# A change to a kernel

A Trainium2 kernel in raw Bass. Each change is traced through the code before it is run; then its result is given, and at the end why.

## The inputs

From the reference program:

~~~python
D_MODEL = 1024
BATCH = 1
SEQ = 512
DEPTH = 1
CHUNK = 64
N_META = 16
N_HEADS = 8
HEAD_DIM = 64
V_HEAD_DIM = 2 * HEAD_DIM
ATT_QK = N_HEADS * 2 * HEAD_DIM
ATT_V = N_HEADS * V_HEAD_DIM
CONV_CH = D_MODEL
CONV_K = 31
D_FF = 2816
FFN_CONV_K = 3
QB = 128
NEG_INF = -1e30
IN_COLS = 2 * ATT_QK + ATT_V + 2 * CONV_CH + 2 * D_MODEL
DEPTH_2 = 2
EXPAND = 2
D_MIX = EXPAND * D_MODEL
D_CONV = D_MIX // 2
D_RET = D_MIX - D_CONV
CONV_GROUPS = 8
CONV_K_2 = 3
RET_HEADS = 8
RET_HEAD_DIM = D_RET // RET_HEADS
CHUNK_2 = 128
ROPE_BASE = 10000.0
NORM_EPS = 1e-6
IN_COLS_2 = 4 * D_CONV + 4 * D_RET
_drawn_inputs = setup_inputs
def setup_inputs(seed=0):
    out = dict(first_inputs(seed))
    for name, value in second_inputs(seed + 1).items():
        if name != "x":
            out[name + "_2"] = value
    return out
def setup_inputs(seed=0):
    import zlib
    import numpy as np
    out = dict(_drawn_inputs(seed))
    spreads = {}
    factors = {'conv_ln_b': 3.718}
    for name, (base, spread) in spreads.items():
        noise = np.random.default_rng([zlib.crc32(name.encode()), seed]).standard_normal(out[name].shape)
        drawn = base * np.exp(spread * noise) if base else spread * noise
        out[name] = __import__('jax').numpy.asarray(drawn.astype(out[name].dtype))
    for name, factor in factors.items():
        out[name] = (out[name] * factor).astype(out[name].dtype)
    return out
~~~

## The kernel

This version passes the check below. Parts that the changes do not touch are left out, as marked.

~~~python
import concourse.bass as bass
from concourse import mybir
from contextlib import ExitStack
class Signal:
    def __init__(self, sem, by=1):
        self.sem, self.by = sem, by
        self.n, self.at, self.known = 0, {}, None
    def begin(self):
        self.known, self.at, self.n = self.at, {}, 0
    def up(self, *step):
        self.n += self.by
        if step:
            self.here(*step)
        return self.sem, self.by
    def here(self, *step):
        assert step not in self.at, step
        self.at[step] = self.n
    def now(self):
        return self, self.n
# ... lines 20 to 23 left out
        self.eng, self.seen = eng, {}
    def wait_ge(self, *signals):
        high = {}
        for signal, value in filter(None, signals):
            high[signal] = max(high.get(signal, 0), value)
        for signal, value in high.items():
            if self.seen.get(signal, 0) < value:
                self.eng.wait_ge(signal.sem, value)
                self.seen[signal] = value
# ... lines 33 to 68 left out
):
    F = mybir.dt.float32
# ... lines 71 to 76 left out
    KT = 8
    NM = 16
    T1 = 528
    TQ = 514
    Q0 = 14
    T2 = 512
    NH = 8
# ... lines 84 to 89 left out
    with ctx:
        BASE = 16512
        LIMIT = 212856
        def at(name, shape, dt, off):
            n = 4
            for s in shape[1:]:
                n *= s
            assert off % 32 == 0 and off + n <= LIMIT, (name, off, n)
            return nc.alloc_sbuf_tensor_at(name, shape, dt, offset=BASE + off).ap()
        o_raw = 0
        o_whi = o_raw + 3 * 8192
# ... lines 101 to 112 left out
        RAW = [at(f"raw{i}", [128, 2048], F, o_raw + 8192 * i) for i in range(3)]
# ... lines 114 to 118 left out
        S1T = [at(f"s1t{i}", [128, 4, 128], F, o_raw + 2 * 8192 + 2048 * i) for i in range(2)]
        WHI.append(at("whi4", [128, 512], R, o_raw + 2 * 8192 + 4096))
        WLO.append(at("wlo4", [128, 512], R, o_raw + 2 * 8192 + 6144))
# ... lines 122 to 134 left out
        wmix = const("wmix", [128, KT])
        rbc = const("rbc", [128, T1])
        cst = const("cst", [128, 20])
        neglam = const("neglam", [128, 1])
        ones_d = const("ones_d", [128, 128])
        wsub = const("wsub", [128, 1])
        wfp = const("wfp", [128, KT])
        wf2 = const("wf2", [128, KT])
        nst = const("nst", [128, 16])
        na = const("na", [128, 16])
        nx = const("nx", [128, 16])
        rcol = const("rcol", [128, 16])
        ast = const("ast", [128, 8, 8])
        ss = const("ss", [128, 16])
        CB, CLNW, CLNB, WMIX, WFFN, WFIN, PRE, POST, CW2 = 31, 32, 33, 34, 35, 36, 37, 39, 41
        H = at("h", [128, KT, T1], F, o_h)
        NHI = at("nhi", [128, KT, T1], R, o_nhi)
        NLO = at("nlo", [128, KT, T1], R, o_nlo)
        NF = at("nf", [128, KT, T1], F, o_nlo)
        C = at("c", [128, KT, TQ], F, o_c)
        CLO = at("clo", [128, KT, TQ], R, o_c)
        U = at("u", [128, KT, 558], F, o_u)
        M = at("m", [128, KT, TQ], F, o_u)
        MLO = at("mlo", [128, KT, TQ], R, o_u)
        K = at("k", [128, NH, T1], F, o_k)
        MHI = at("mhi", [128, KT, T1], R, o_k)
        V_ = at("v", [128, 5, D], F, o_v)
        Q = at("q", [128, NH, TQ], F, o_q)
        GA = at("ga", [128, NH, TQ], F, o_ga)
        XT = at("xt", [128, 4, D], F, o_k)
        XM = at("xm", [128, D], F, o_ga + 10368)
        JUNK = [at(f"junk{i}", [128, D], F, o_q + 4096 * i) for i in range(2)]
        RV = at("rv", [128, D], F, o_u + 4480)
        FA = at("fa", [128, 128], F, o_u + 4480 + 4096)
        FB = at("fb", [128, 128], F, o_u + 4480 + 4608)
        LAM = at("lam", [128, 4, 64], F, o_ga)
        NX = at("nx0", [128, KT, T1], F, o_v)
        XHI = [at(f"xhi{i}", [128, 4, 264], R, o_v + 4224 * i) for i in range(4)]
        o_xs = (o_ga + 6144, o_q, o_q + 4224, o_ga + 1024)
        XLO, XS = [[at(f"{n}{i}", [128, 4, 264], dt, o) for i, o in enumerate(o_xs)] for n, dt in (("xlo", R), ("xs", F))]
        FM = at("fm", [128, 128], F, o_v + 16384)
        DG = at("dg", [128, 5, 128], F, o_ga + 6144)
        SG = [at(f"sg{i}", [128, T1], F, o_q + 12224 + 2112 * i) for i in range(2)]
        VT = [at(f"vt{i}", [128, T1], F, o_q + 12224 + 2112 * i) for i in range(2)]
        LNS = at("lns", [128, TQ], F, o_ga + 10368)
        SQ = [at(f"sq{i}", [128, TQ], F, o_ga + 10368 + 2080 * (1 + i)) for i in range(2)]
        LNR = rbc[:, 0:TQ]
# ... lines 182 to 187 stand in the diff
        ps_h = ctx.enter_context(nc.psum_tensor("ps", [128, 4096], F))
        P = ps_h[:, :]
        o_zr = o_t + 1024
        o_cs = o_t + 5120 + 8192 + 8192 + 4096 + 4096 + 4160
        SQF = [at(f"sqf{i}", [128, TQ], F, o_v + 2080 * i) for i in range(2)]
        SUM = at("sum", [128, TQ], F, o_v + 4160)
        SUM2 = at("sum2", [128, TQ], F, o_v + 6240)
        DGF = at("dgf", [128, 5, 128], F, o_v + 8320)
        ZR = [at(f"zr{i}", [128, 516], F, o_zr + 2080 * i) for i in range(5)]
        Y = [at(f"y{i}", [128, T2], F, o_zr + 10400 + 2048 * i) for i in range(5)]
        SHI, SLO, SF = [[at(f"{n}{i}", [128, 4, 258], dt, o_c + 32768 + 8256 * i + o) for i in range(4)]
                        for n, dt, o in (("shi", R, 0), ("slo", R, 4128), ("sf", F, 4128))]
        FAR = at("far", [128, 192], F, o_t)
        COS, SIN = at("cos", [128, T2], F, o_cs), at("sin", [128, T2], F, o_cs + 2048)
        TB = [at(f"tb{i}", [128, T2], F, o_zr + 20640 + 2048 * i) for i in range(4)]
        TI = at("ti", [128, T2], I32, o_zr + 20640 + 2048 * 4)
        AHI = at("ahi", [128, 8, T2], R, o_c)
        ALO = at("alo", [128, 8, T2], R, o_c + 16384)
        AF = at("af", [128, 8, T2], F, o_c + 16384)
        MXH = at("mxh", [128, 16, T2], R, o_c)
        THI = [at(f"thi{i}", [128, 4, 256], R, o_c + 8192 * i) for i in range(4)]
        TLO = [at(f"tlo{i}", [128, 4, 256], R, o_c + 8192 * i + 4096) for i in range(4)]
        TF = [at(f"tf{i}", [128, 4, 256], F, o_c + 8192 * i + 4096) for i in range(4)]
        XW = [at(f"xw{i}", [128, 4, 256], F, o_c + 32768 + 8192 + 4096 * i) for i in range(2)]
        MXL = at("mxl", [128, 16, T2], R, o_c + 32768)
        MXF = at("mxf", [128, 16, T2], F, o_c + 32768)
        off = [o_t]
        def temp(name, shape, dt=F, size=None):
            a = off[0]
            n = 4
            for q in shape[1:]:
                n *= q
            off[0] += size or n
            return at(name, shape, dt, a)
        OSC, VSC = [at(n, [128, 4, NH], F, o_t + 768 + 128 * i) for i, n in enumerate(("osc", "vsc"))]
        off[0] += 1024
        SW = [temp(f"sw{i}", [128, T2]) for i in range(2)]
        KTK = at("ktk", [128, 3, 128], F, off[0] - 4096)
        STATE = at("state", [128, 3, 128], F, off[0] - 4096 + 1536)
        QR = [temp(f"qr{i}", [128, T2]) for i in range(2)]
        KR = [temp(f"kr{i}", [128, T2]) for i in range(2)]
        VTK = [temp(f"vtk{i}", [128, 4, 128]) for i in range(2)]
        ZT = [at(f"zt{i}", [128, T2], F, off[0] + 2048 * i) for i in range(2)]
        SZ = temp("sz", [128, 4, 256])
        OX = at("ox", [128, KT, T2], F, o_t + 5120)
        SD = temp("sd", [128, 4, 128])
        VTK += [temp("vtk2", [128, 4, 128]), at("vtk3", [128, 4, 128], F, o_c + 65536 - 2048)]
# ... lines 235 to 247 left out
        SPAN = [slice(0, 258), slice(256, TQ)]
        TWO = [slice(0, 256), slice(256, 512)]
        HALVES = [range(0, 4), range(4, 8)]
        SIZES = [128, 128, 128, 128, 2]
        slots = []
        win = w_in[0]
        plan = []
        def unit(src, slots):
            plan.append((src, slots))
        def cols(w, c0, r0=0, nk=KT, n=256):
            return w[128 * r0:128 * (r0 + nk), c0:c0 + n].rearrange("(k p) c -> p k c", p=128)
        BY_COL = [(0, KT, 0, 128), (0, KT, 128, 256)]
# ... lines 260 to 264 left out
        for c0 in (1024, 2048, 0):
            for j in range(4):
                unit(cols(win, c0 + 256 * j), SEVEN if c0 == 1024 else BY_COL)
        for c0 in (5120, 5376, 6144, 6400, 6656, 6912, 5632, 5888):
            unit(cols(win, c0), BY_COL)
        for j in range(4):
            unit(cols(w_conv_out[0], 256 * j), BY_COL)
# ... lines 272 to 278 left out
        for a, b in GROUPS:
            for j in range(a, b):
                unit(cols(w_up[0], 256 * j), BY_K if j == 0 else SEVEN if j in GATES_BY_SEVEN else BY_COL)
                unit(cols(w_up[0], FF + 256 * j), SEVEN if j in VALUES_BY_SEVEN else BY_COL)
# ... lines 283 to 289 left out
        def part(w, c0, at_):
            unit(cols(w, c0), BY_K if len(at_) == 2 else SEVEN)
# ... lines 292 to 315 left out
        for u, (src, ss_) in enumerate(plan):
            for n, box in enumerate(ss_):
                slots.append((u, box, n == len(ss_) - 1))
        for a, b in swaps:
            slots[a], slots[b] = slots[b], slots[a]
        assert len(place) == len(slots)
        before = [max((r for r in range(s) if place[r] == place[s]), default=None) for s in range(len(slots))]
# ... lines 323 to 325 left out
        def box_of(s):
            u, box, final = slots[s]
            return u, box[4] if len(box) > 4 else None, final
        IN_PLAIN, IN_REST = 12, 28
        BY_GPSIMD = [s for s, (u, box, _) in enumerate(slots) if 2 <= u < IN_REST and (len(box) < 5 or box[4] > 0)]
        slot_of = {(u, box[4]): s for s, (u, box, _) in enumerate(slots) if len(box) > 4}
# ... lines 332 to 337 left out
        def s1_of(u):
            return sevens.index(u) % 2
        def split_views(s):
            u, box, _ = slots[s]
            k0, k1, c0, c1 = box[:4]
            n = (k1 - k0) * (c1 - c0)
            raw = S1T[s1_of(u)] if box[4:] == (1,) else raw_of(u)[:, k0:k1, c0:c1]
            return [z[place[s]][:, 0:n].rearrange("p (k c) -> p k c", k=k1 - k0) for z in (WHI, WLO)] + [raw]
        class Weights:
# ... lines 347 to 353 left out
            def split_lo(self):
                u, _, final = slots[self.ready]
# ... lines 356 to 361 left out
            def fill(self, upto):
                while self.ready < min(upto, len(slots)) and self.room(self.ready):
# ... lines 364 to 366 left out
            def fill_hi(self, upto):
                while self.halves < min(upto, len(slots)) and self.room(self.halves):
                    self.split_hi()
            def prep(self):
# ... lines 371 to 373 left out
                if s < len(slots) and slots[s][0] in self.loaded and self.room(s):
# ... lines 375 to 378 left out
            def done(self, s=None):
                self.gone.add(next(i for i in range(len(slots)) if i not in self.gone) if s is None else s)
# ... lines 381 to 395 left out
        def gates_in(j):
            return [K[:, 6 + c, :] for c in range(2)] if j % 2 else SG
        def in_banks(q):
            return [[0, 1, 2], [3, 4, 5]][IN_SEVENS.index(q) % 2]
# ... lines 400 to 413 left out
        ORDER = (1, 2, 0, 3)
# ... lines 415 to 425 left out
        for i in range(32):
            if i >= 2 and ORDER[(i - 2) % 4] == 3:
                spare_bank(i, "turn", i - 2)
            if i % 4 == 3 and i >= 8:
                spare_bank(i, "head", i // 4 - 2)
            if i >= 3:
                spare_bank(i, "values", i - 3)
        for name in (("values", 29), ("turn", 31), ("values", 30), ("values", 31), ("head", 6), ("head", 7)):
# ... lines 434 to 436 left out
        def head(i):
            t = ORDER[i % 4]
            return i // 4, t, NM + 128 * (t + 1)
        def step_of(h, t):
            return 4 * h + ORDER.index(t)
        def where(i):
            return (PN[:, i % 2], 0, [(i % 2 * 2,), (i % 2 * 2 + 1,)]) if ORDER[i % 4] < 3 else (PW2, 496, [(0, 1), (2, 3)])
        PARTS_X = [(slice(0, 272), (0, 1, 2)), (slice(272, T1), (3, 4))]
# ... lines 445 to 449 left out
        STS, PW, AM, OM, SQM = [ones_d[0:n, a:b] for n, a, b in
                                ((NM, 32, 64), (32, 64, 80), (NM, 80, 96), (128, 96, 112), (128, 112, 128))]
# ... lines 452 to 470 left out
        ADD_PIECES = {0: ("scores", 0), 3: ("states", 0), 6: ("mix_values", 0), 13: ("turn_back", 0), 15: ("scores", 1),
# ... lines 472 to 496 left out
        T, V, A, G = [Signal(sem(f"{n}_done")) for n in ("tensor", "vector", "scalar", "gpsimd")]
# ... lines 498 to 504 left out
        signals = [T, V, A, G, *X_IN, ROWS_IN, FM_IN, FR_IN, LAM_IN, CST_IN, POS_IN, FAR_IN, PBC_IN, *EARLY_IN, *RAW_IN,
# ... lines 506 to 514 left out
        def key_in(h):
            return halves_of(("in_k", h // 2), h % 2)
# ... lines 517 to 524 left out
        def low_in(s):
            return G("lo", s) if s in BY_GPSIMD else V("lo", s)
        def tensor_program(eng):
# ... lines 528 to 536 left out
            def free(*banks):
                return [t for b in banks for t in empty[b]]
            def warm(n):
                for _ in range(n):
                    on.wait_ge(G("ones"))
                    eng.matmul(P[:, 0:128], ones, ones, start=True, stop=True)
            def products(s, ks, xh, xl, ready, dst, first, final, steps, base=0, banks=None):
                hi, lo, _ = split_views(s)
                claims = [free(*b) for b in banks] if first else None
# ... lines 546 to 579 left out
            def seven(q, banks, hook, direct, sums, evicted):
# ... lines 581 to 583 left out
                left, right = slice(0, 128), slice(128, 256)
# ... lines 585 to 595 left out
                product(1, o_a, s0, ah[:, 0:4, :], al[:, 0:4, :], direct(0, 0), True, True, *free(banks[0]))
                hook(0)
                product(2, o_b, s0, ah[:, 4:8, :], al[:, 4:8, :], direct(1, 0), True, True, *free(banks[1]))
# ... lines 599 to 602 left out
                product(4, o_c, s0 + 1, ch, cl, sums(1), True, True, *free(banks[2]))
# ... lines 604 to 617 left out
            on.wait_ge(FM_IN("in"), G("ident"))
            eng.transpose(P[:, 3584:3592], FM[0:KT, :], ident[0:KT, 0:KT]).then_inc(*T.up("wmix"))
            emptied([7], A("wmix"))
            def turn_x(fs, part, bank):
                c = 0
                for f in fs:
                    for t in PARTS_X[part][1]:
                        n = 128 if t else NM
                        src = XT[:, t - 1, 128 * f:128 * f + 128] if t else XM[0:NM, 128 * f:128 * f + 128]
                        on.wait_ge(X_IN[t]("in"), G("ident"), *free(bank))
# ... lines 628 to 634 left out
            def spread_tokens(part, bank):
                c = 512 * bank
                for t in PARTS_X[part][1]:
                    n = 128 if t else NM
                    on.wait_ge(V("dg", t), G("ones"), *free(bank))
# ... lines 640 to 684 left out
            for f in range(KT):
                on.wait_ge(ROWS_IN("in"), G("ident"), *free(2))
# ... lines 687 to 689 left out
            on.wait_ge(FR_IN("in"), *free(3))
# ... lines 691 to 699 left out
            def turn_values(h):
                src, b = VT[h % 2], 2 * PAIR["turn_v", h]
                on.wait_ge(A("vt", h), *free(b, b + 1))
                for t in range(4):
                    turned = eng.transpose(P[:, 512 * b + 128 * t:512 * b + 128 * t + 128], src[:, NM + 128 * t:NM + 128 * t + 128], ident)
                turned.then_inc(*T.up("turn_v", h))
                eng.transpose(P[0:NM, 512 * b + 512:512 * b + 640], src[:, 0:NM], ident).then_inc(*T.up("turn_vm", h))
                emptied([b], A("v", h))
                emptied([b + 1], A("vm", h))
            for h in range(NH):
                tile(("v", h), T1, NHI, NLO, tokens_in, A("vt", h))
                if h:
                    turn_values(h - 1)
            for h in range(NH):
                tile(("q", h), TQ, NHI, NLO, tokens_in, A("q", h), Q0)
                if h == 0:
                    turn_values(7)
            for n in range(2):
                emptied([6 + n], V("tap", 6 + n, 30))
            def ln_mean():
                on.wait_ge(V("sum", 7), *free(6))
                eng.matmul(z3[:, 0:256], ones_d, LNS[:, 0:256], start=True, stop=True)
                on.wait_ge(*free(7))
                eng.matmul(z3[:, 256:TQ], ones_d, LNS[:, 256:TQ], start=True, stop=True).then_inc(*T.up("mean"))
                emptied([6, 7], V("centre", 7))
            def ln_var():
                for t, n in enumerate(SIZES):
                    on.wait_ge(V("squares", 7), *free(6))
                    eng.matmul(P[0:n, 3072 + t:3073 + t], LNS[:, 128 * t:128 * t + n], ones[:, 0:1], start=True, stop=True) \
                        .then_inc(*T.up("var", t))
                emptied([6], V("var_all"), V("var_rest"))
            def ln_spread():
                for t, n in enumerate(SIZES):
                    dg = SQ[t // 4][0:n, 128 * (t % 4):128 * (t % 4) + n]
                    on.wait_ge(V("ln_dg", t), *free(6, 7))
                    eng.matmul(z3[:, 128 * t:128 * t + n], ones[0:n, :], dg, start=True, stop=True).then_inc(*T.up("ln_spread", t))
                emptied([6, 7], A("ln_spread"))
            def mini_scores():
                on.wait_ge(V("mini_upper"), V("mini_lower"), *[t for h in range(NH) for t in key_in(h)], *free(6))
                for h in range(NH):
                    mm = eng.matmul(P[0:NM, MB + 4 * h:MB + 4 * h + 4], K[:, h, 0:NM], BDQ[:, h, :], start=True, stop=True)
                mm.then_inc(*T.up("mini_scores"))
                emptied([6], V("mini_var"))
            for i, (kind, f) in enumerate(GATES):
                tile(("gate", i), TQ, NHI, NLO, tokens_in, A("gate_" + kind, f), Q0, {9: ln_mean, 12: ln_var}.get(i))
                if i == 13:
                    ln_spread()
                elif i == 14:
                    mini_scores()
            def conv_in(k):
                return A("ch", k), V("cl", k)
            def scores(i):
                h, t, nk = head(i)
# ... lines 753 to 761 stand in the diff
            def turn(i):
                h, t, nk = head(i)
                a = P0[i % 3]
                mb = SPARE["turn", i] if t == 3 else 4
                mc = 512 * mb if t == 3 else 2048 + 384
                on.wait_ge(V("a", i), *free(4, mb))
                eng.transpose(P[0:NM, mc:mc + 128], a[:, 0:NM], ident).then_inc(*T.up("turn_am", i))
                for j in range(t + 1):
                    turned = eng.transpose(P[:, 2048 + 128 * j:2176 + 128 * j], a[:, NM + 128 * j:NM + 128 * j + 128], ident)
                turned.then_inc(*T.up("turn_a", i))
                emptied([4, mb], A("at_m", i))
            def values(i):
                h, t, nk = head(i)
                at_, vc = AT[i % 2], slice(128 * h, 128 * h + 128)
                b = SPARE["values", i]
                o = P[:, 512 * b:512 * b + 128]
                on.wait_ge(A("at", i), A("at_m", i), A("v", h), A("vm", h), *free(b))
                eng.matmul(o, at_[:, 4, :], V_[:, 0, vc], start=True, stop=False)
                for j in range(t + 1):
                    mm = eng.matmul(o, at_[:, j, :], V_[:, 1 + j, vc], start=False, stop=j == t)
                mm.then_inc(*T.up("values", i))
                emptied([b], A("o_squares", i))
            def head_out(h, *evicted):
                b = SPARE["head", h]
                for j in range(4):
                    on.wait_ge(A("y", h, j), *free(b))
                    eng.transpose(P[:, 512 * b + 128 * j:512 * b + 128 * j + 128], OS[4 * (h % 2) + j], ident).then_inc(*T.up("head_out", h, j))
                emptied([b], *evicted)
            def mini(i):
                if i == 0:
                    on.wait_ge(A("mini_scores"))
                    eng.transpose(P[0:32, MB + 64:MB + 80], STS, ident[0:NM, 0:NM]).then_inc(*T.up("mini_turned"))
                elif i == 2:
                    on.wait_ge(V("mini_p"))
                    eng.matmul(P[0:NM, MB + 96:MB + 112], PW, cst[0:32, 4:20], start=True, stop=True).then_inc(*T.up("mini_p"))
                elif i == 3:
                    on.wait_ge(A("mini_p"), *[t for h in range(NH) for t in (A("v", h), A("vm", h))])
                    for h in range(NH):
                        mm = eng.matmul(P[:, MB + 128 + 2 * h:MB + 130 + 2 * h], V_[0:NM, 0, 128 * h:128 * h + 128],
                                        AM[:, 2 * h:2 * h + 2], start=True, stop=True)
                    mm.then_inc(*T.up("mini_values"))
                elif i == 5:
                    on.wait_ge(V("mini_squares"), G("ones"))
                    eng.matmul(P[:, MB + 160:MB + 176], ones, SQM, start=True, stop=True).then_inc(*T.up("mini_mean"))
            def first_conv(ks):
                if ks[0] == 0:
                    next_slot()
# ... lines 809 to 826 left out
            for i in range(32):
                r, h = i % 4, i // 4
                if i != 1:
                    scores(i)
                if r == 3:
                    T.here("scored", h)
                if i == 0:
                    scores(1)
# ... lines 835 to 912 left out
                            tile(("up", f), TQ, NHI, NLO, ffn_in(g), A("zr", f) if g else V("zr", f))
# ... lines 914 to 917 left out
                            tile(("up", f), TQ, NHI, NLO, ffn_in(g), A("zr", f) if g else V("zr", f))
# ... lines 919 to 932 left out
            def columns(step, src, bank, c0, after):
                for t in range(4):
                    on.wait_ge(after, *(free(bank) if c0 == 0 else ()))
                    mm = eng.matmul(P[:, 512 * bank + c0 + t:512 * bank + c0 + t + 1], src[:, 128 * t:128 * t + 128], ones[:, 0:1],
                                    start=True, stop=True)
                mm.then_inc(*T.up(*step))
            def spread(step, base, bank, ready, src=DG2, n=4):
                for t in range(n):
                    on.wait_ge(ready(t), *free(bank))
# ... lines 942 to 961 left out
            def add_scores(l, p, c):
                z1, z2 = 512 * R0, 512 * R1
                on.wait_ge(V("rot", l, p, "k", c), V("rot", l, p, "q", c), *free(R0))
                for n in range(4):
                    x = slice(128 * n, 128 * n + 128)
                    mm = eng.matmul(P[:, z1 + 128 * n:z1 + 128 * n + 128], KR[c][:, x], QR[c][:, x], start=True, stop=True)
                mm.then_inc(*T.up("ret_scores", l, p, c))
                on.wait_ge(*free(R1))
# ... lines 970 to 976 left out
            def add_states(l, p, c):
                z = 512 * R1
                on.wait_ge(A("kt", l, p, c), *values_in(l, p), *free(R1))
# ... lines 980 to 983 left out
            def mix_values(l, p, c):
                z = 512 * R0
                for it in range(4):
                    o = P[:, z + 128 * it:z + 128 * it + 128]
                    on.wait_ge(V("sd", l, p, c), *values_in(l, p), *free(R0))
# ... lines 989 to 994 left out
            def turn_back(l, p, c):
                z = 512 * R1
                for it in range(4):
                    y = SD[:, it, :] if p else SZ[:, it, 128 * c:128 * c + 128]
                    on.wait_ge(A("yr", l, p, c, it) if p else V("yr", l, p, c, it), *free(R1))
# ... lines 1000 to 1003 left out
            def residual(t, g):
                for f in range(4):
                    on.wait_ge(*ret_x(1, 4 * g + f), *free(R1))
                    turned = eng.transpose(P[:, 512 * R1 + 128 * f:512 * R1 + 128 * f + 128],
                                           H[:, 4 * g + f, NM + 128 * t:NM + 128 * t + 128], ident)
# ... lines 1009 to 1012 left out
            def piece(l, p, name, c):
                if name == "scores":
# ... lines 1015 to 1061 left out
            def half_mean(n, bank):
                for t in (2 * n, 2 * n + 1):
                    on.wait_ge(V("sum4", 7, n), *free(bank))
# ... lines 1065 to 1067 left out
            def half_rows(n, bank):
                for i, t in enumerate((2 * n, 2 * n + 1)):
                    on.wait_ge(V("half_dg", n, i), *free(bank))
# ... lines 1071 to 1097 left out
            for l in range(2):
                T.here("layer", l)
                for p in range(4):
# ... lines 1101 to 1120 left out
                    for name, bb, ks in (("v", bv, 2), ("z", bz, 4)):
# ... lines 1122 to 1124 left out
                        for k in range(KT):
# ... lines 1126 to 1130 left out
                            for i, (x_, w_) in enumerate(((NHI, hi), (NLO, hi), (NHI, lo))):
                                for t in range(4):
                                    b = bb[t]
                                    if k + i == 0:
                                        on.wait_ge(*free(b))
# ... lines 1136 to 1175 left out
            def part(k, s, t, g):
                hi, lo, _ = split_views(s)
                b, w = 2 * t + g, slice(512 * g, 512 * g + 512)
                for i, (x_, w_) in enumerate(((MXH, hi), (MXL, hi), (MXH, lo))):
                    on.wait_ge(V("lo", s), *mix_in(1)(k), *(free(b) if k == 0 else ()))
# ... lines 1181 to 1193 left out
        def scalar_program(eng):
            on = On(eng)
            side, beats = Side(), Beats()
            def high(s):
# ... lines 1198 to 1203 left out
                on.wait_ge(raw_in(u, slots[s][1][0]))
# ... lines 1205 to 1253 left out
            def square_x(t):
                src = XT[:, t - 1, :] if t else XM[0:NM, :]
                n = 128 if t else NM
# ... lines 1257 to 1263 left out
            def rms_x(part):
                c = slice(PARTS_X[part][1][0], PARTS_X[part][1][-1] + 1)
# ... lines 1266 to 1345 left out
            for q in IN_SEVENS:
# ... lines 1347 to 1356 left out
                else:
                    seven(q, [U[:, n + c, 30:558] if kind == "in_u" else K[:, n + c, :] for c in range(2)], in_banks(q), (), (), hook, width=264)
            def turn_values(h):
# ... lines 1360 to 1363 left out
                on.wait_ge(T("turn_vm", h), G("meta"))
                eng.activation(V_[0:NM, 0, 128 * h:128 * h + 128], P[0:NM, b + 512:b + 640], ACT.Copy).then_inc(*A.up("vm", h))
# ... lines 1366 to 1372 left out
            for h in range(NH):
# ... lines 1374 to 1376 left out
                eng.activation(Q[:, h, :], tile_dst(PAIR["q", h], TQ)[0], ACT.Copy, scale=0.125).then_inc(*A.up("q", h))
# ... lines 1378 to 1384 left out
            for i, (kind, f) in enumerate(GATES):
# ... lines 1386 to 1407 left out
                elif i == 14:
                    on.wait_ge(T("mini_scores"))
                    eng.activation(STS, P[0:NM, MB:MB + 32], ACT.Copy).then_inc(*A.up("mini_scores"))
# ... lines 1411 to 1415 left out
            def soften(i):
                h, t, nk = head(i)
                sv, c0, banks = where(i)
                col = ast[:, i % 8, :]
                for m, buf in enumerate((P0[i % 3], P1[i % 2])):
# ... lines 1421 to 1425 left out
                    eng.activation(buf[:, 0:nk], sv[:, m, c0:c0 + nk], ACT.Exp, bias=col[:, m:m + 1], accum_out=col[:, 2 + m:3 + m]) \
                        .then_inc(*A.up("exp", i, m))
            def turn(i):
                h, t, nk = head(i)
# ... lines 1430 to 1434 left out
                on.wait_ge(T("turn_am", i), G("at_rows", i % 2))
                eng.activation(at_[0:NM, 4, :], P[0:NM, mc:mc + 128], ACT.Copy).then_inc(*A.up("at_m", i))
            def values(i):
                h, t, nk = head(i)
# ... lines 1439 to 1452 left out
            def mini(i):
# ... lines 1454 to 1457 left out
                elif i == 2:
                    on.wait_ge(T("mini_p"))
                    eng.activation(AM, P[0:NM, MB + 96:MB + 112], ACT.Copy).then_inc(*A.up("mini_p"))
# ... lines 1461 to 1517 left out
            for n, x in enumerate((slice(0, 256), slice(256, TQ))):
# ... lines 1519 to 1574 left out
                    eng.activation(ZR[n][:, 0:TQ], tile_dst(PAIR["up", f], TQ)[0], ACT.Copy).then_inc(*A.up("zr", f))
# ... lines 1576 to 1613 left out
            def down_parts(f):
                on.wait_ge(V("hsum", f), V("wfp"))
                eng.activation(NHI[:, f, 0:T2], H[:, f, NM:T1], ACT.Copy, scale=wfp[:, f:f + 1]).then_inc(*A.up("dh", f))
            def last_sum(f):
                on.wait_ge(V("hsum", f), V("sum2", f - 2) if f > 1 else V("sum_squares", 6 + f))
                eng.activation(SQF[f % 2][:, 0:T2], H[:, f, NM:T1], ACT.Square).then_inc(*A.up("square_last", f))
# ... lines 1620 to 1697 left out
            def token_sums(l):
                for what, n in TOKEN_SUMS:
                    if what == "copy":
                        for i in range(4):
                            col = cv[:, 4 * n + i, PRE + 1:PRE + 2] if l else wfp[:, 4 * n + i:4 * n + i + 1]
                            on.wait_ge(*ret_x(l, 4 * n + i), T("halves") if l else T("layer", 0), V("wfp"))
                            eng.activation(XW[n][:, i, :], H[:, 4 * n + i, NM + 256:NM + 512], ACT.Copy, scale=col) \
# ... lines 1705 to 1723 left out
            def mix_out():
# ... lines 1725 to 1739 left out
                for j, banks in enumerate(([4, 5], [0, 1], [2, 3])):
# ... lines 1741 to 1745 left out
                    for c in range(2):
                        f = 2 * j + c
                        out_square(f, 0, bank_dst(banks[c])[0], slice(0, T2), T("mix", f))
                        out_keep(f, 0, bank_dst(banks[c])[0], slice(0, T2))
# ... lines 1750 to 1784 left out
            def half_scales(n):
                c = slice(2 * n, 2 * n + 2)
# ... lines 1787 to 1791 left out
            def renew(n, f):
                g = f - 1
                if 0 <= g < KT:
                    on.wait_ge(V("new", n, g))
                    eng.activation(NHI[:, g, TWO[n]], H[:, g, NM + 256 * n:NM + 256 * n + 256], ACT.Copy, scale=cv[:, g, PRE + 1:PRE + 2]) \
                        .then_inc(*A.up("rh", n, g))
            def square_sum(f):
                on.wait_ge(*ret_x(1, f), V("sum3", f - 2) if f > 1 else V("sum4", 6 + f, 1))
                eng.activation(XA[f % 2], H[:, f, NM:T1], ACT.Square).then_inc(*A.up("square_new", f))
# ... lines 1801 to 1822 left out
            for l in range(2):
# ... lines 1824 to 1869 left out
                def scores(p, c):
# ... lines 1871 to 1907 left out
                def residual(t, g):
                    yield
                    if g:
                        on.wait_ge(T("residual", t, g), *sums_in(1))
                        eng.activation(H[:, 4 * g:4 * g + 4, NM + 128 * t:NM + 128 * t + 128],
# ... lines 1913 to 1943 left out
                for p in range(4):
# ... lines 1945 to 2006 left out
                    for n, kind in enumerate("xcbz"):
# ... lines 2008 to 2018 left out
                        def hook(m):
                            tick(2)
                            if 7 * n + m in pieces:
                                name, c = pieces[7 * n + m]
                                if name == "scores":
                                    beats.start(scores(p, c))
# ... lines 2025 to 2067 left out
        def vector_program(eng):
# ... lines 2069 to 2088 left out
            def rsqrt_steps(step, o, v, a, *after):
                on.wait_ge(*after)
                eng.tensor_scalar(o.bitcast(I32), v.bitcast(I32), 1, None, ALU.logical_shift_right).then_inc(*V.up())
                t = V.now()
# ... lines 2093 to 2095 left out
                t = V.now()
                for n in range(3):
# ... lines 2098 to 2100 left out
                    t = V.now()
# ... lines 2102 to 2104 left out
                    t = V.now()
# ... lines 2106 to 2108 left out
                    t = V.now()
# ... lines 2110 to 2112 left out
            def newton(step, o, v, a, *after):
                on.wait_ge(*after)
                eng.reciprocal(o, a).then_inc(*V.up())
                on.wait_ge(V.now())
                eng.scalar_tensor_tensor(a, o, -0.5, o, ALU.mult, ALU.mult).then_inc(*V.up())
                on.wait_ge(V.now())
                eng.tensor_tensor(a, a, v, ALU.mult).then_inc(*V.up())
                on.wait_ge(V.now())
# ... lines 2121 to 2153 left out
            def rms_x(part):
                ts_ = PARTS_X[part][1]
                c = slice(ts_[0], ts_[-1] + 1)
# ... lines 2157 to 2159 left out
                for t in ts_:
                    n = 128 if t else NM
                    on.wait_ge(V("rms_x", part), G("ident"))
# ... lines 2163 to 2237 left out
            def conv_steps(j):
                fs, early = slice(2 * j, 2 * j + 2), [U[:, 2 * j:2 * j + 2, 14 + e:45 + e] for e in range(2)]
# ... lines 2240 to 2270 left out
            def gated(j):
                for c in range(2):
# ... lines 2273 to 2277 left out
                    on.wait_ge(A("sg", j, c), G("pad"))
# ... lines 2279 to 2281 left out
            for q in IN_SEVENS:
                kind, j = q
                dst = {"in_g": gates_in(j), "in_u": [U[:, 2 * j + c, 30:558] for c in range(2)], "in_k": [K[:, 2 * j + c, :] for c in range(2)]}[kind]
# ... lines 2285 to 2295 left out
            for i in range(2):
                on.wait_ge(LAM_IN("in"))
                eng.tensor_tensor(LAM[:, 2 * i, :], LAM[:, 2 * i, :], LAM[:, 2 * i + 1, :], ALU.mult).then_inc(*V.up())
                on.wait_ge(V.now())
# ... lines 2300 to 2302 left out
            on.wait_ge(V.now())
# ... lines 2304 to 2318 left out
            def ln_var():
                eng.memset(nx[:, 0:5], 1.0).then_inc(*V.up())
                on.wait_ge(T("var", 4), V.now())
# ... lines 2322 to 2324 left out
            for i in range(16):
# ... lines 2326 to 2334 left out
                elif i == 12:
# ... lines 2336 to 2338 left out
                    eng.tensor_copy(BDQ[0:64, :, 0:2], Q[0:64, :, 0:2]).then_inc(*V.up("mini_upper"))
                    eng.tensor_copy(BDQ[64:128, :, 2:4], Q[64:128, :, 0:2]).then_inc(*V.up("mini_lower"))
# ... lines 2341 to 2359 left out
            def highest(i):
                h, t, nk = head(i)
                sv, c0, banks = where(i)
                on.wait_ge(T("scores", i, 1, 0 if t < 3 else NM))
                eng.memset(sv[0:64, :, c0 + nk - 64:c0 + nk], -1e30).then_inc(*V.up())
                mask = V.now()
                breath()
                on.wait_ge(mask)
                eng.tensor_reduce(ast[:, i % 8, 0:2], sv[:, :, c0:c0 + nk], AX.X, ALU.max, negate=True).then_inc(*V.up("max", i))
            def combine(i):
                h, t, nk = head(i)
# ... lines 2371 to 2373 left out
                t_r = V.now()
# ... lines 2375 to 2377 left out
                t_c = V.now()
                breath()
                on.wait_ge(t_c)
                eng.scalar_tensor_tensor(P0[i % 3][:, 0:nk], P1[i % 2][:, 0:nk], col[:, 6:7], P0[i % 3][:, 0:nk], ALU.mult, ALU.add) \
                    .then_inc(*V.up("a", i))
            def head_norm(h):
                c = slice(4 * (h % 4), 4 * (h % 4) + 4)
                on.wait_ge(*[A("o_squares", step_of(h, t)) for t in range(4)])
                eng.tensor_scalar(nx[:, c], ss[:, c], 1.0 / 128, EPS, ALU.mult, ALU.add).then_inc(*V.up())
                t = V.now()
# ... lines 2388 to 2390 left out
            def head_out(h):
                b = SPARE["head", h]
# ... lines 2393 to 2405 left out
            def mini(i):
# ... lines 2407 to 2409 left out
                elif i == 1:
# ... lines 2411 to 2414 left out
                    on.wait_ge(V.now())
                    eng.tensor_tensor(na[0:32, 1:2], rcol[0:32, 0:1], nx[0:32, 1:2], ALU.mult).then_inc(*V.up())
                    on.wait_ge(V.now())
# ... lines 2418 to 2421 left out
                elif i == 6:
# ... lines 2423 to 2428 left out
                    on.wait_ge(V.now(), V("wsub"), *[A("gate_a", h) for h in range(NH)])
# ... lines 2430 to 2493 left out
            b = SPARE["head", 7]
            for n, x in enumerate((slice(2, 256), slice(256, TQ))):
# ... lines 2496 to 2498 left out
            cuts = slice(0, 256), slice(256, TQ)
# ... lines 2500 to 2531 left out
            def ffn_stats():
                eng.memset(nx[:, 0:5], 1.0).then_inc(*V.up())
                on.wait_ge(T("ffn_mean", 4), V.now())
                eng.tensor_scalar(nx[:, 0:4], P[:, 0:4], 1.0 / D, EPS, ALU.mult, ALU.add).then_inc(*V.up())
                on.wait_ge(V.now())
# ... lines 2537 to 2552 left out
            def up_rest(f):
# ... lines 2554 to 2560 left out
                on.wait_ge(V.now())
# ... lines 2562 to 2577 left out
                    eng.tensor_tensor(ZR[n][:, 0:TQ], tile_dst(PAIR["up", f], TQ)[0], rbc[:, 0:TQ], ALU.mult).then_inc(*V.up("zr", f))
# ... lines 2579 to 2622 left out
            def tables():
                t = POS_IN("in")
                magic = 12582912.0
                for what in TABLES:
# ... lines 2627 to 2645 left out
                    t = V.now()
                    yield
            def down_steps(g, j, final):
                for f in (2 * j, 2 * j + 1):
                    hx = H[:, f, NM:T1]
# ... lines 2651 to 2655 left out
                for f in (2 * j, 2 * j + 1) if final else ():
                    on.wait_ge(A("dh", f))
                    eng.scalar_tensor_tensor(NLO[:, f, 0:T2], H[:, f, NM:T1], wfp[:, f:f + 1], NHI[:, f, 0:T2].bitcast(F), ALU.mult, ALU.subtract) \
# ... lines 2659 to 2723 left out
            def stats(l):
# ... lines 2725 to 2727 left out
                if l == 0:
# ... lines 2729 to 2733 left out
                    on.wait_ge(V.now(), T("mean2"))
# ... lines 2735 to 2749 left out
                on.wait_ge(V.now())
# ... lines 2751 to 2756 left out
            def final_norms():
                for f in range(KT):
                    on.wait_ge(A("r_final"), V("hsum", f), V("wfp"), A("dh", f), V("dl", f), *sums_in(0))
                    eng.scalar_tensor_tensor(H[:, f, NM:T1], H[:, f, NM:T1], cv[:, f, WFIN:WFIN + 1], SUM4, ALU.mult, ALU.mult) \
                        .then_inc(*V.up("final", f))
                    yield
            def token_sums(l):
# ... lines 2764 to 2766 left out
                h = [H[:, 4 * i:4 * i + 4, NM:NM + 256] for i in range(2)]
# ... lines 2768 to 2796 left out
            def mix_out():
# ... lines 2798 to 2811 left out
                for j in range(3):
# ... lines 2813 to 2817 left out
                    for f in (2 * j, 2 * j + 1):
                        out_square(f, 0, slice(0, T2))
# ... lines 2820 to 2851 left out
            def half_scales(n, bank):
                z, c = 512 * bank, slice(2 * n, 2 * n + 2)
# ... lines 2854 to 2858 left out
                t = V.now()
# ... lines 2860 to 2862 left out
                t = V.now()
# ... lines 2864 to 2866 left out
                t = V.now()
# ... lines 2868 to 2875 left out
            def renew(n, f, others=iter(())):
# ... lines 2877 to 2882 left out
                if 0 <= g < KT:
                    hx = H[:, g, NM + 256 * n:NM + 256 * n + 256]
# ... lines 2885 to 2888 left out
                if 0 <= g < KT:
                    hx = H[:, g, NM + 256 * n:NM + 256 * n + 256]
# ... lines 2891 to 2924 left out
            for l in range(2):
# ... lines 2926 to 2951 left out
                def scores(p, c):
# ... lines 2953 to 2964 left out
                def mix_values(p, c):
                    sd_read[0] = T("mixed", l, p, c)
                    z, h, cc = 512 * R0, 2 * p + c, slice(4 * c, 4 * c + 4)
# ... lines 2968 to 2972 left out
                    rsqrt(("ret_rsqrt", l, p, c), rcol[:, cc], nx[:, cc], na[:, cc], V.now())
# ... lines 2974 to 2990 left out
                def residual(t, g):
                    yield
                    if g == 0:
                        on.wait_ge(T("residual", t, 0), *sums_in(1))
                        eng.tensor_copy(H[:, 0:4, NM + 128 * t:NM + 128 * t + 128],
# ... lines 2996 to 3038 left out
                for p in range(4):
# ... lines 3040 to 3095 left out
                    for n, kind in enumerate("xcbz"):
                        if kind == "z" or (l, p, kind) == (1, 0, "c"):
                            side.run()
                        def hook(m):
                            tick(2)
                            if 7 * n + m in pieces:
                                name, c = pieces[7 * n + m]
                                if name == "scores":
                                    beats.start(scores(p, c))
# ... lines 3105 to 3131 left out
                mix_low(l, 10, 11)
                if l == 0:
                    mix_out()
            eng.memset(nst[:, 0:1], EPS).then_inc(*V.up("eps"))
            for k in range(13):
                for _ in range(4):
                    tick(2)
                w.take()
                if k < 4:
                    mix_low(1, *[(4, 5), (6, 7), (12, 13), (14, 15)][k])
                w.done()
            for _ in range(3):
                w.take()
            for t in range(4):
                for g in range(2):
                    b, x = 2 * t + g, slice(512 * g, 512 * g + 512)
                    on.wait_ge(A("square_out", t, g))
                    if g:
                        eng.tensor_tensor(nx[:, t:t + 1], ss[:, 2 * t:2 * t + 1], ss[:, b:b + 1], ALU.add).then_inc(*V.up("out_sum", t))
                        on.wait_ge(V("out_sum", t))
                        eng.tensor_scalar(nx[:, 8 + t:9 + t], nx[:, t:t + 1], 1.0 / D, EPS, ALU.mult, ALU.add).then_inc(*V.up("out_var", t))
                    on.wait_ge(PBC_IN("in"))
                    eng.tensor_tensor(OUT[:, t, x], P[:, 512 * b:512 * b + 512], PBC[:, x], ALU.mult).then_inc(*V.up("out_scaled", t, g))
                newton(("out_rms", t), rcol[:, t:t + 1], nx[:, 8 + t:9 + t], na[:, t:t + 1], A("out_root", t), V("out_var", t))
                cuts = [(0, 8)] if t < 3 else [(0, 4), (4, 8)]
                for n, (f0, f1) in enumerate(cuts):
                    o = OUT[:, t, 128 * f0:128 * f1].rearrange("p (f c) -> p f c", c=128)
                    on.wait_ge(V("out_rms", t), V("out_scaled", t, 1), V("xt", t, 0), A("xt", t, 1))
                    eng.scalar_tensor_tensor(o, o, rcol[:, t:t + 1], H[:, f0:f1, NM + 128 * t:NM + 128 * t + 128], ALU.mult, ALU.add) \
                        .then_inc(*V.up("out_ready", t, n))
        def gpsimd_program(eng):
            on = On(eng)
            eng.memset(ones, 1.0).then_inc(*G.up("ones"))
            eng.memset(ident, 0.0).then_inc(*G.up("zero"))
            on.wait_ge(G("zero"))
            eng.affine_select(out=ident, in_=ident, compare_op=ALU.not_equal, fill=1.0, base=0, pattern=[[-1, 128]],
                              channel_multiplier=1).then_inc(*G.up("ident"))
            eng.memset(ones_d, 1.0 / D).then_inc(*G.up())
            def first_sum(n):
                if n < len(sevens):
                    u = sevens[n]
                    on.wait_ge(QUARTER_IN[n % 2]("unit", u))
                    eng.dma_start(S1T[n % 2], plan[u][0][:, 4:8, 128:256], accum_op=ALU.add).then_inc(*SUM_IN[n % 2].up("unit", u))
            def third_sum(u):
                on.wait_ge(raw_in(u))
                eng.dma_start(quarters_of(u)[1], plan[u][0][:, 0:4, 0:128], accum_op=ALU.add).then_inc(*THIRD_IN[s1_of(u)].up("unit", u))
            def low(s):
# ... lines 3179 to 3184 stand in the diff
            on.wait_ge(T("cf"))
            eng.memset(U[:, :, 0:30], 0.0).then_inc(*G.up("pad"))
            for u in range(2, IN_PLAIN):
                low(slot_of[u, 1])
                low(slot_of[u, 2])
                if u + 1 < IN_PLAIN:
                    third_sum(u + 1)
                low(slot_of[u, 3])
                first_sum(sevens.index(u) + 2)
            for s in BY_GPSIMD:
                if slots[s][0] < IN_PLAIN:
                    continue
# ... lines 3197 to 3206 stand in the diff
                if box_of(s)[1] == 1:
                    first_sum(sevens.index(u) + 2)
                v = follows[u]
                if final and v and plan[v][1] is SEVEN:
                    third_sum(v)
        def sync_program(eng):
            on = On(eng)
            def load_half(u, half):
                src, dst = plan[u][0], raw_of(u)
                k = slice(half[0], half[-1] + 1)
                signal = RAW_IN[rawbuf[u]] if half[0] else EARLY_IN[u]
                eng.dma_start(dst[:, k, :], src[:, k, :]).then_inc(*signal.up("unit", u))
            eng.dma_start(XM[0:NM, :], meta_tokens).then_inc(*X_IN[0].up("in"))
            for t in range(4):
                eng.dma_start(XT[:, t, :], x[0, 128 * t:128 * t + 128, :]).then_inc(*X_IN[1 + t].up("in"))
                if t in (1, 2):
                    load_half(t - 1, HALVES[0])
            load_half(0, HALVES[1])
            load_half(1, HALVES[1])
            for r, n, src in ROWS:
                eng.dma_start(RV[r:r + n, :], src).then_inc(*ROWS_IN.up())
            ROWS_IN.here("in")
            blocks = ffn_dw_w[0].rearrange("t (j c) -> t j c", c=128)
            for dst, src in ((FA[0:44, :], blocks[0]), (FA[44:88, :], blocks[1]), (FB[0:44, :], blocks[2]),
                             (FB[44:88, :], ffn_dw_b[0].rearrange("(j c) -> j c", c=128)), (FB[88:89, :], subln_w)):
                eng.dma_start(dst, src).then_inc(*FR_IN.up())
            FR_IN.here("in")
            for n, src in enumerate((lambda_q1, lambda_k1, lambda_q2, lambda_k2)):
                eng.dma_start(LAM[:, n, :], src.to_broadcast([128, 64])).then_inc(*LAM_IN.up())
            LAM_IN.here("in")
            eng.dma_start(cst, shape_consts).then_inc(*CST_IN.up("in"))
            def first_sum(n):
                if n < len(sevens):
                    u = sevens[n]
                    if n > 1:
                        on.wait_ge(V("second_sum", sevens[n - 2]), low_in(slot_of[sevens[n - 2], 1]))
                    eng.dma_start(S1T[n % 2], plan[u][0][:, 0:4, 128:256]).then_inc(*QUARTER_IN[n % 2].up("unit", u))
            first_sum(0)
            first_sum(1)
            for s, (u, box, final) in enumerate(slots):
                if s == slots.index((first_ffn + 1, BY_COL[0], False)):
                    on.wait_ge(V("nl", 7, False))
                    eng.dma_start(TI, positions_2[0].unsqueeze(0).to_broadcast([128, T2])).then_inc(*POS_IN.up("in"))
                elif s == len(slots) - 263:
                    on.wait_ge(V("al", 2 * NFF - 1), T("up_all", 2))
                    eng.dma_start(FAR, decay).then_inc(*FAR_IN.up("in"))
                elif s == len(slots) - 14:
                    on.wait_ge(T("mixed_all"))
                    eng.dma_start(PBC, post_norm_2[1:2, :].to_broadcast([128, D])).then_inc(*PBC_IN.up("in"))
                if box_of(s)[1] == 1:
                    first_sum(sevens.index(u) + 2)
# ... lines 3258 to 3327 left out
~~~

## The check

Each version is built for the chip and then run in the instruction-level simulator with its race detector on. The run must end, and the outputs must be finite and agree with the reference within bounds. A version can fail by a data race, a semaphore race, a deadlock, NaN or inf, wrong values, a read of memory that it has not written, or a refusal by the build. The simulator fills memory that was never written with NaN and refuses most reads of bytes that still belong to an earlier tile.

## Change 1, to the kernel above

~~~diff
--- before.py
+++ after.py
@@ -182,6 +182,7 @@
         TAPS, EARLY_SUM = at("taps", [128, 2, 2, 31], F, o_end + 512), at("early_sum", [128, 2, 2], F, o_end + 1024)
         P0 = [at(f"p0_{i}", [128, T1], F, o_nlo + 2112 * i) for i in range(3)]
         P1 = [at(f"p1_{i}", [128, T1], F, o_nlo + 2112 * (3 + i)) for i in range(2)]
+        QZ = [at(f"qz{m}", [128, 4, 128], F, o_raw + 2 * 8192 + 4096 + 2048 * m) for m in range(2)]
         AT = [at(f"at{i}", [128, 5, 128], F, o_nlo + 2112 * 5 + 2560 * i) for i in range(2)]
         OS = [at(f"os{i}", [128, 128], F, o_end + 512 * i if i < 2 else o_nlo + 15680 + 512 * (i - 2)) for i in range(4)]
         OS += [rbc[:, 128 * i:128 * i + 128] for i in range(4)]
@@ -753,9 +754,8 @@
                 sv, c0, banks = where(i)
                 for a, b in [(0, nk)] if t < 3 else [(0, NM), (NM, nk)]:
                     for m in range(2):
-                        r = slice(64 * m, 64 * m + 64)
-                        on.wait_ge(A("q", h), *key_in(h), *free(*banks[m]))
-                        eng.matmul(sv[:, m, c0 + a:c0 + b], Q[r, h, 2 + 128 * t:130 + 128 * t], K[r, h, a:b], start=True, stop=True) \
+                        on.wait_ge(G("qz", i), *key_in(h), *free(*banks[m]))
+                        eng.matmul(sv[:, m, c0 + a:c0 + b], QZ[m][:, i % 4, :], K[:, h, a:b], start=True, stop=True) \
                             .then_inc(*T.up("scores", i, m, a))
                 for m in range(2):
                     emptied(banks[m], A("exp", i, m))
@@ -3179,6 +3179,16 @@
                 hi, lo, raw = split_views(s)
                 on.wait_ge(A("hi", s))
                 eng.tensor_tensor(lo, raw, hi.bitcast(F), ALU.subtract).then_inc(*G.up("lo", s))
+            def spread_queries(i):
+                h, t, nk = head(i)
+                for m in range(2):
+                    r = slice(64 * m, 64 * m + 64)
+                    on.wait_ge(G.now(), A("q", h), i >= 4 and T("scores", i - 4, m, 0 if ORDER[(i - 4) % 4] < 3 else NM))
+                    op = eng.tensor_copy(QZ[m][r, i % 4, :], Q[r, h, 2 + 128 * t:130 + 128 * t])
+                    if m:
+                        op.then_inc(*G.up("qz", i))
+                    else:
+                        op.then_inc(*G.up())
             first_sum(0)
             first_sum(1)
             third_sum(2)
@@ -3197,10 +3207,18 @@
                 if s == slots.index((IN_PLAIN, BY_COL[0], False)) + 2:
                     on.wait_ge(T("keys"), A("square_x", 0))
                     eng.memset(V_[:, 0, :], 0.0).then_inc(*G.up("meta"))
+                    for m in range(2):
+                        eng.memset(QZ[m], 0.0).then_inc(*G.up())
+                elif s == slots.index((IN_REST - 2, BY_COL[0], False)):
+                    for i in range(4):
+                        spread_queries(i)
                 low(s)
             for i in range(2):
                 on.wait_ge(T("gate", 15))
                 eng.memset(AT[i][:, 4, :], 0.0).then_inc(*G.up("at_rows", i))
+            for i in range(4, 32):
+                spread_queries(i)
+            on.wait_ge(G.now())
             for s, (u, box, final) in enumerate(slots):
                 if u < IN_PLAIN:
                     continue
~~~

### Trace

1. The hunks, in order.
- Hunk 1 adds `QZ[0..1]`, each [128, 4, 128] fp32, at `o_raw + 2*8192 + 4096 + 2048*m`.
- Hunk 2, tensor `scores(i)`: the matmul takes `QZ[m][:, i % 4, :]` and all 128 partitions of `K`, and waits on `G("qz", i)` in place of `A("q", h)`.
- Hunk 3 adds `spread_queries(i)` on GpSimd: two `tensor_copy` ops from `Q` halves into `QZ`, with waits on G, A and T.
- Hunk 4 adds two memsets of `QZ` after the `meta` memset, `spread_queries(0..3)` at the first slot of unit 26, `spread_queries(4..31)` after the `at_rows` memsets, and a closing `on.wait_ge(G.now())`.

2. Bytes of `QZ`. One tensor takes 4 × 128 × 4 = 2048 bytes per partition. With `o_raw = 0`, `QZ[0]` covers [20480, 22528) and `QZ[1]` covers [22528, 24576). Both offsets are multiples of 32 and far below `LIMIT`, so the assert in `at` holds.

3. Who else owns those bytes? `RAW[2]` covers [16384, 24576). `S1T[0..1]` cover [16384, 20480) and do not overlap `QZ`. Two printed lines match exactly:
`WHI.append(at("whi4", [128, 512], R, o_raw + 2 * 8192 + 4096))`, which is 2048 bytes at 20480, the range of `QZ[0]`;
`WLO.append(at("wlo4", [128, 512], R, o_raw + 2 * 8192 + 6144))`, which is 2048 bytes at 22528, the range of `QZ[1]`.
`split_views(s)` reaches these through `z[place[s]][:, 0:n]`. With 512 columns they hold only boxes with n ≤ 512. A `BY_COL` box has n = 8 × 128 = 1024 and does not fit. The views `plan[u][0][:, 0:4, 128:256]` and `S1T` of shape [128, 4, 128] show that the seven-product units work on quarters of 512 elements, which do fit. The lines that build `place`, `SEVEN` and `rawbuf` are left out.

4. When is `QZ` live, in plan units? `IN_PLAIN, IN_REST = 12, 28`. The printed loops give 12 units for c0 = 1024, 2048, 0 and 8 gate units. The first four (keys) are `SEVEN`, so counting back from `IN_PLAIN = 12` puts keys at 8..11, values at 12..15, queries at 16..19 and gates at 20..27, which ends at `IN_REST`. The `w_conv_out` units 28..31 are `BY_COL`. The memset stands at the third slot of the plain units, the first copies at unit 26, and the last read is `scores(31)`. The next printed `SEVEN` units belong to `w_up`, after attention.

5. Is the memset ordered after the last use of `whi4` and `wlo4` by the sevens? The writers are ScalarE `high(s)` and `low(s)`, and the readers are the `product` matmuls in `seven`. The memsets follow `on.wait_ge(T("keys"), A("square_x", 0))` on the GpSimd queue, and `low(s)` for units 2..11 stands earlier there, each awaited by TensorE through `low_in`. The line that places `T("keys")` is left out. Its position at the switch from key units to plain units fits the end of the key products, but nothing printed proves that it covers the last reader.

6. Could `RAW[2]` or `whi4` be rewritten while `QZ` is live? `S1T` and `whi4` already share `RAW[2]`, so that buffer is out of the raw rotation while sevens run. Whether it rejoins for plain units 12..31 depends on `rawbuf`, which is not printed. The tail of `gpsimd_program` also runs `first_sum` and `third_sum` for later sevens, but these now follow the spread loop and target `S1T` and raw quarters. This stays an open risk without a printed line behind it.

7. Are the zeros written before they are read? The memsets cover all of `QZ[m]` under the name `qz{m}`. The copies write `QZ[0][0:64, slot]` and `QZ[1][64:128, slot]`; the other halves stay zero for all 32 trips. The Trainium skill, "GPSIMD Engine Reference", warns that consecutive Pool instructions are no barrier between the Q7 cores. Each copy begins with `on.wait_ge(G.now(), ...)`, which waits for every earlier G increment, the memsets included. `G("qz", i)` comes from the m = 1 copy, which itself waited for the m = 0 copy, so one wait covers both operands.

8. Slot reuse by hand, with `ORDER = (1, 2, 0, 3)`.
- i = 0: h = 0, t = 1, slot 0, source `Q[r, 0, 130:258]`; `i >= 4 and ...` is False and `filter(None, signals)` drops it.
- i = 3: t = 3, source columns 386:514, within TQ = 514.
- i = 4: h = 1, slot 0, waits `T("scores", 0, m, 0)`, the only reader of `QZ[m][:, 0]` since t < 3 gives one range.
- i = 7: waits `T("scores", 3, m, 16)`. For t = 3 the readers are a = 0 and a = NM, and a = NM is issued last. The Trainium skill, "TensorE: Matmul & The Clock Gate", states that matmuls start and end in program order, so both reads are covered.
- i = 31: slot 3, waits `T("scores", 27, m, 16)`, a name the tensor program creates.

9. The dropped wait `A("q", h)` moves to GpSimd, the only reader of `Q` in this path, and TensorE inherits it through `G("qz", i)`. Later overwriting of `Q` used to follow the score matmuls, and those now follow the copies, so that order is kept.

10. Is there a wait cycle? At unit 26 GpSimd waits on `A("q", 0)`, which depends on unit 16, long split. After the `at_rows` memsets GpSimd waits on `scores(i - 4)`. TensorE reaches `scores(i - 4)` through `turn` and `values` of earlier steps, which need `G("at_rows")` and `G("meta")`, both issued before the loop. The tensor order 0, 1, 2, 3 needs only the early copies. `BY_GPSIMD` stops at u < 28, so the conv weights used inside the attention loop are split by VectorE. The sums in the GpSimd tail are delayed until `scores(27)`; they serve `SEVEN` units, of which none is printed among 28..31. No printed cycle results.

11. Legality and values. The copies are SBUF to SBUF, fp32, with equal start partitions 0 or 64, and touch no PSUM. The matmul has fp32 `lhsT` [128, 128] and `rhs` [128, b − a], both from partition 0, with the output unchanged. The zero half multiplies the other half of `K[:, h]`, which `key_in(h)` guards and which the old m loop read as well, so it is finite and contributes exactly 0. The gates alias `K[:, 6 + c]` only before the keys are written. The scores equal the old ones.

12. Weighing. No printed line yields a certain fault. The riskiest new access is the memset over the bytes of `whi4`, `wlo4` and the top of `RAW[2]`. It is closed on the earlier side by `on.wait_ge(T("keys"), A("square_x", 0))`, and on the later side by the `BY_COL` boxes being too large for those buffers. The remaining risks, in order, are a race with a load into `RAW[2]` or an early split into `whi4`, then a delayed `third_sum`. All rest on unprinted lines. The forecast is a pass, with moderate confidence.

Verdict before the run: it passes the check (chance of passing: 57 in 100).

### Result

The version failed with a data race.

~~~text
RaceCondition: Serialization hazard (Pool instruction with Q7 core 0 reading SBUF partitions 64-79 then Pool instruction with Q7 core 4 reading SBUF partitions 64-79): the earlier instruction is Pool instruction #101 and engine Pool is only synchronized with Pool instructions through #100 when the current instruction issues; two Q7 cores both reading, or both writing, the same 16 SBUF partitions at the same time can corrupt data and hang the Pool engine (seen on trn2 hardware). Make the Pool engine wait for the earlier instruction's completion before it issues the current one.
Earlier instruction:
I-22392 :  PL TensorCopy wait:S[gpsimd_done]>=73 out=[dt.float32@qz1_134_set+33152:[[512, 64], [1, 128]]] in=[dt.float32@q_94_set+263554:[[4112, 64], [1, 128]]]  update:S[gpsimd_done]++1
Current instruction:
I-22394 :  PL TensorTensor wait:S[scalar_done]>=225 out=[dt.float32r@wlo0_55_set:[[1024, 128], [1, 1024]]] in=[dt.float32@raw0_49_set:[[2048, 128], [256, 8], [1, 128]], dt.float32@whi0_52_set:[[1024, 128], [1, 1024]]] op=AluOpType.subtract  update:S[gpsimd_done]++1
~~~

## Trying a fix

The earlier instruction is the `m = 1` copy of a `spread_queries` call: it waits for `gpsimd_done>=73` and reads `Q` from partition 64. Q7 cores are counted from the operand's start partition, so core 0 serves partitions 64-79. The current instruction is `low(s)`: it waits only for `scalar_done>=225` and reads `raw0` and `whi0` from partition 0, so core 4 serves partitions 64-79. Inside the helper, `G.now()` separates consecutive copies, but after `spread_queries(3)` the loop falls straight into `low(s)`, which has no wait on G. The early loop that the change added sets this off. A repair can supply a wait for the last copy, count 74, before `low(s)`. One wait after the four calls suffices; the later loop already ends in `on.wait_ge(G.now())`.

~~~diff
--- before.py
+++ after.py
@@ -3213,4 +3213,5 @@
                     for i in range(4):
                         spread_queries(i)
+                    on.wait_ge(G.now())
                 low(s)
             for i in range(2):
~~~

The wait holds `low(s)` until the copy on partitions 64-127 has completed, so cores 0 and 4 cannot meet on partitions 64-79. It awaits an increment already issued on the same queue, adds none and takes no space, so it brings no cycle. The remaining risk is a hidden fault after unit 26: a load into `RAW[2]` while `QZ` is live, or the tail sums delayed by the later loop. A pass is more likely than not. Chance of passing: 76 in 100.

The patched version passed the check.

The pass confirms that a wait for the last of the eight early copies before `low(s)` removes the reported hazard and that no second fault shows in the simulator; the patched version was not run on a chip. The patch cures the fault: the wait makes the last early copy complete before `low(s)` and every later Pool instruction is issued. It gives up the overlap of that copy with the first `low(s)` after it and keeps all of the change. The code shows no other place to mend.

## Why change 1 failed

The deciding rule comes from the message: two Q7 cores must not both read, or both write, the same 16 partitions at the same time. The Trainium skill, "GPSIMD Engine Reference", states that consecutive Pool instructions are no barrier between cores. Before the change, the printed Pool compute instructions all started at partition 0, which kept each core on its own partitions without any wait. The message reports corruption and hangs on trn2 hardware.

The trace in hindsight. No step looked at the instruction after the last early copy. Step 7 cited the Q7 warning but applied it only backwards: "Each copy begins with `on.wait_ge(G.now(), ...)`". Step 11 passed the copies as "equal start partitions 0 or 64" without asking which Q7 cores serve a 64-partition operand that starts at 64. The sentence of step 12 "No printed line yields a certain fault" is false: the diff and the printed `low(s)` show a copy from partition 64 followed by a full-width `tensor_tensor` with no wait on G between them. The diff shows the asymmetry: a closing wait after the late loop, none after the early one.

Step 4 holds: the printed loop makes c0 = 1024 the four `SEVEN` units, and counting back from `IN_PLAIN` puts them at 8..11. The risks ranked in step 12 (`whi4`, `RAW[2]`, `third_sum`) stand unchanged in the patched version and were not reported there.

To carry over. When the operands of two GpSimd compute instructions start at different partitions, work out which Q7 core serves each group of 16 partitions. If two different cores would both read, or both write, the same group, the later instruction needs a wait for the completion of the earlier one, even where the two share no tensor. Check this before and after every inserted instruction, at every call site.
